# A change to a kernel

A Trainium2 kernel in raw Bass for eight cores. Each change is traced through the code before it is run; then its result is given, and at the end why.

## The reference

~~~python
import math
import jax, jax.numpy as jnp
from jax import lax
import numpy as np
D_MODEL = 1024
BATCH = 32
SEQ = 2048
DEPTH = 1
HEAD_DIM = 64
SB_HEADS = 8
DIL_GROUPS = ((128, 1), (512, 4), (2048, 16))
DIL_HEADS = 4
MEM_HEADS = 4
MEM_HEAD_DIM = 128
MEM_LEN = 256
N_BRANCHES = 3
D_FF = ((-(-8 * D_MODEL // 3) + 255) // 256) * 256
BLOCK = 128
ROPE_THETA = 10000.0
NORM_EPS = 1e-6
NEG_INF = -1e30
SB_W = SB_HEADS * HEAD_DIM
DIL_W = DIL_HEADS * HEAD_DIM
MEM_W = MEM_HEADS * MEM_HEAD_DIM
IN_SPLITS = (SB_W,) * 3 + (DIL_W,) * (3 * len(DIL_GROUPS)) + (MEM_W,)
D_IN = sum(IN_SPLITS)
kernel_name = 'hybrid_stickbreak_dilated_memory_block'
def rms_norm(x, g):
    xf = x.astype(jnp.float32)
    y = xf * lax.rsqrt(jnp.mean(xf * xf, axis=-1, keepdims=True) + NORM_EPS)
    return (y * g.astype(jnp.float32)).astype(x.dtype)
def rope(x, pos):
    dh = x.shape[-1]
    half = dh // 2
    inv_freq = ROPE_THETA ** (-jnp.arange(half, dtype=jnp.float32) * 2.0 / dh)
    ang = pos.astype(jnp.float32)[:, None] * inv_freq[None, :]
    cos = jnp.cos(ang)[None, :, None, :]
    sin = jnp.sin(ang)[None, :, None, :]
    xf = x.astype(jnp.float32)
    x1, x2 = xf[..., :half], xf[..., half:]
    return jnp.concatenate([x1 * cos - x2 * sin, x2 * cos + x1 * sin], axis=-1).astype(x.dtype)
def stick_breaking_attention(q, k, v):
    B, S, H, dh = q.shape
    scale = dh ** -0.5
    outs = []
    for i in range(S // BLOCK):
        t0 = i * BLOCK
        t1 = t0 + BLOCK
        z = jnp.einsum('bqhd,bkhd->bhqk', q[:, t0:t1], k[:, :t1]).astype(jnp.float32) * scale
        t_pos = t0 + jnp.arange(BLOCK)[:, None]
        s_pos = jnp.arange(t1)[None, :]
        causal = s_pos < t_pos
        log_beta = jax.nn.log_sigmoid(z)
        log_keep = jnp.where(causal, jax.nn.log_sigmoid(-z), 0.0)
        log_keep_after = lax.cumsum(log_keep, axis=3, reverse=True) - log_keep
        weight = jnp.where(causal, jnp.exp(log_beta + log_keep_after), 0.0)
        outs.append(jnp.einsum('bhqk,bkhd->bqhd', weight, v[:, :t1].astype(jnp.float32)))
    return jnp.concatenate(outs, axis=1).astype(q.dtype)
def banded_attention(q, k, v, span):
    N, L, H, dh = q.shape
    nb = -(-L // BLOCK)
    pad = nb * BLOCK - L
    padf = lambda t: jnp.pad(t, ((0, 0), (0, pad), (0, 0), (0, 0))).reshape(N, nb, BLOCK, H, dh)
    qb, kb, vb = padf(q), padf(k), padf(v)
    prev = lambda t: jnp.concatenate([jnp.zeros_like(t[:, :1]), t[:, :-1]], axis=1)
    kk = jnp.concatenate([prev(kb), kb], axis=2)
    vv = jnp.concatenate([prev(vb), vb], axis=2)
    s = jnp.einsum('nbqhd,nbkhd->nbhqk', qb, kk).astype(jnp.float32) * (dh ** -0.5)
    qi = jnp.arange(BLOCK)[:, None] + BLOCK
    kj = jnp.arange(2 * BLOCK)[None, :]
    dist = qi - kj
    band = (dist >= 0) & (dist <= span)
    has_prev = (jnp.arange(nb)[:, None, None] > 0) | (kj[None] >= BLOCK)
    valid = band[None] & has_prev
    s = jnp.where(valid[None, :, None], s, NEG_INF)
    m = jnp.max(s, axis=-1, keepdims=True)
    p = jnp.exp(s - m)
    den = jnp.sum(p, axis=-1, keepdims=True)
    o = jnp.einsum('nbhqk,nbkhd->nbhqd', p, vv.astype(jnp.float32)) / den
    lse = (m + jnp.log(den))[..., 0]
    o = o.transpose(0, 1, 3, 2, 4).reshape(N, nb * BLOCK, H, dh)[:, :L]
    lse = lse.transpose(0, 1, 3, 2).reshape(N, nb * BLOCK, H)[:, :L]
    return o, lse
def dilated_window_attention(q, k, v, window, dilation):
    B, S, H, dh = q.shape
    L = S // dilation
    def to_sub(t):
        return t.reshape(B, L, dilation, H, dh).transpose(0, 2, 1, 3, 4).reshape(B * dilation, L, H, dh)
    o, lse = banded_attention(to_sub(q), to_sub(k), to_sub(v), window // dilation)
    o = o.reshape(B, dilation, L, H, dh).transpose(0, 2, 1, 3, 4).reshape(B, S, H, dh)
    lse = lse.reshape(B, dilation, L, H).transpose(0, 2, 1, 3).reshape(B, S, H)
    return o, lse
def memory_cross_attention(q, k, v):
    s = jnp.einsum('bshd,bmhd->bhsm', q, k).astype(jnp.float32) * (q.shape[-1] ** -0.5)
    p = jax.nn.softmax(s, axis=-1)
    return jnp.einsum('bhsm,bmhd->bshd', p, v.astype(jnp.float32)).astype(q.dtype)
def setup_inputs(seed: int = 0) -> dict:
    key = jax.random.key(seed)
    ks = jax.random.split(key, 20)
    def w(k, shape, fan_in):
        return jax.random.normal(k, shape, jnp.float32) * (fan_in ** -0.5)
    def gain(k):
        return 1.0 + 0.05 * jax.random.normal(k, (DEPTH, D_MODEL), jnp.float32)
    return {
        'x': jax.random.normal(ks[0], (BATCH, SEQ, D_MODEL), jnp.float32),
        'mem': jax.random.normal(ks[1], (BATCH, MEM_LEN, D_MODEL), jnp.float32),
        'g_pre_mix': gain(ks[2]),
        'g_post_mix': gain(ks[3]),
        'g_pre_ffn': gain(ks[4]),
        'g_post_ffn': gain(ks[5]),
        'g_mem': gain(ks[6]),
        'w_in': w(ks[7], (DEPTH, D_MODEL, D_IN), D_MODEL),
        'w_mem_kv': w(ks[8], (DEPTH, D_MODEL, 2 * MEM_W), D_MODEL),
        'w_br_sb': w(ks[9], (DEPTH, SB_W, D_MODEL), SB_W),
        'w_br_dil': w(ks[10], (DEPTH, DIL_W, D_MODEL), DIL_W),
        'w_br_mem': w(ks[11], (DEPTH, MEM_W, D_MODEL), MEM_W),
        'w_gate': w(ks[12], (DEPTH, D_MODEL, N_BRANCHES * D_MODEL), D_MODEL),
        'b_gate': 0.02 * jax.random.normal(ks[13], (DEPTH, N_BRANCHES * D_MODEL), jnp.float32),
        'w_o': w(ks[14], (DEPTH, D_MODEL, D_MODEL), D_MODEL),
        'w_ffn_in': w(ks[15], (DEPTH, D_MODEL, 2 * D_FF), D_MODEL),
        'w_ffn_out': w(ks[16], (DEPTH, D_FF, D_MODEL), D_FF),
    }
def reference(x, mem, g_pre_mix, g_post_mix, g_pre_ffn, g_post_ffn, g_mem, w_in, w_mem_kv,
              w_br_sb, w_br_dil, w_br_mem, w_gate, b_gate, w_o, w_ffn_in, w_ffn_out):
    B, S, D = x.shape
    pos = jnp.arange(S)
    split_idx = [int(i) for i in np.cumsum(IN_SPLITS)[:-1]]
    n_g = len(DIL_GROUPS)
    for l in range(DEPTH):
        h = rms_norm(x, g_pre_mix[l])
        proj = jnp.einsum('bsd,de->bse', h, w_in[l])
        parts = jnp.split(proj, split_idx, axis=-1)
        heads = lambda t, n, dh: t.reshape(B, S, n, dh)
        q_a, k_a, v_a = (heads(t, SB_HEADS, HEAD_DIM) for t in parts[0:3])
        o_a = stick_breaking_attention(q_a, k_a, v_a).reshape(B, S, SB_W)
        outs, lses = [], []
        for g, (window, dilation) in enumerate(DIL_GROUPS):
            q_g, k_g, v_g = (heads(t, DIL_HEADS, HEAD_DIM) for t in parts[3 + 3 * g: 6 + 3 * g])
            o_g, lse_g = dilated_window_attention(rope(q_g, pos), rope(k_g, pos), v_g, window, dilation)
            outs.append(o_g)
            lses.append(lse_g)
        alpha = jax.nn.softmax(jnp.stack(lses, axis=0), axis=0)[..., None]
        o_b = jnp.sum(alpha * jnp.stack(outs, axis=0), axis=0).astype(x.dtype).reshape(B, S, DIL_W)
        q_c = heads(parts[3 + 3 * n_g], MEM_HEADS, MEM_HEAD_DIM)
        kv_m = jnp.einsum('bmd,de->bme', rms_norm(mem, g_mem[l]), w_mem_kv[l])
        k_m = kv_m[..., :MEM_W].reshape(B, MEM_LEN, MEM_HEADS, MEM_HEAD_DIM)
        v_m = kv_m[..., MEM_W:].reshape(B, MEM_LEN, MEM_HEADS, MEM_HEAD_DIM)
        o_c = memory_cross_attention(q_c, k_m, v_m).reshape(B, S, MEM_W)
        y_a = jnp.einsum('bse,ed->bsd', o_a, w_br_sb[l])
        y_b = jnp.einsum('bse,ed->bsd', o_b, w_br_dil[l])
        y_c = jnp.einsum('bse,ed->bsd', o_c, w_br_mem[l])
        gates = jax.nn.sigmoid(jnp.einsum('bsd,de->bse', h, w_gate[l]) + b_gate[l]).reshape(B, S, N_BRANCHES, D)
        merged = gates[:, :, 0] * y_a + gates[:, :, 1] * y_b + gates[:, :, 2] * y_c
        mix = jnp.einsum('bsd,de->bse', merged, w_o[l])
        x = x + rms_norm(mix, g_post_mix[l])
        h2 = rms_norm(x, g_pre_ffn[l])
        gu = jnp.einsum('bsd,df->bsf', h2, w_ffn_in[l])
        f = jax.nn.silu(gu[..., :D_FF]) * gu[..., D_FF:]
        f = jnp.einsum('bsf,fd->bsd', f, w_ffn_out[l])
        x = x + rms_norm(f, g_post_ffn[l])
    return x
~~~

## The kernel

This version passes the check below. Parts that the changes do not touch are left out, as marked.

~~~python
import contextlib
import numpy as np
import concourse.bass as bass
import concourse.mybir as mybir
from concourse.bass_utils import run_bass_kernel_spmd
F32 = mybir.dt.float32
BF16 = mybir.dt.bfloat16
I32 = mybir.dt.int32
AF = mybir.ActivationFunctionType
ALU = mybir.AluOpType
SEQ = 2048
D = 1024
MEM = 256
NCORES = 8
NTB = SEQ // 128
EPS = 1e-6
D_FF = 2816
NJ = D_FF // 128
T8 = 4096
MT = 8 * 384 + 10 * 128
OFF_XW = 0
OFF_VA = 8192
OFF_VB = 12288
OFF_YW = 18432
OFF_QC = 30720
OFF_KV = 34816
OFF_M = 43008
OFF_WO = OFF_M + 8 * MT
OFF_FI = OFF_WO + 2 * T8
OFF_FO = OFF_FI + 11 * T8
TOT = OFF_FO + NJ * 1024
assert TOT == 153600
C_COS = 0
C_SIN = 2048
C_GPM = 4096
C_GPF = 5120
C_GTPM = 6144
C_GTPF = 6152
C_GTMEM = 6160
C_BG = 6168
NCF = 6192
NCB = 1536
SH = 2048
class Sched:
    ENGS = ("pe", "act", "dve", "pool", "sp")
    EPOCH = 20000
    GRAN = {"ps": 2048, "small": 4}
    def __init__(self, tag=""):
        self.tag = tag
        self.ops = []
        self.lastw = {}
        self.readers = {}
        self.dma_cnt = {}
        self.dry = False
        self.cache = {}
        self.last = {}
    def split(self, sub, flag):
        fk = self.expand([flag])
        deps = {i for k, i in self.last.items() if not (isinstance(k, tuple) and k[1].startswith("cv"))}
        deps |= {self.lastw[k] for k in fk if k in self.lastw}
        for eng in self.ENGS:
            self.ops.append(dict(eng=eng, fn=None, deps=set(deps), dma=None, sig=None, need=False, sub=(sub, flag.bitcast(I32))))
# ... lines 63 to 91 left out
    def expand(self, xs):
        out = []
        for x in xs:
            if isinstance(x, (tuple, str)):
                out.append(x)
            else:
                out.extend(self.keys(x))
        return out
# ... lines 100 to 208 left out
class Jobs:
    def __init__(self):
        self.queue = []
        self.live = []
        self.t = 0
    def at(self, t, gen):
        self.queue.append((t, len(self.queue), gen))
        self.queue.sort(key=lambda q: q[:2])
    def tick(self):
        while self.queue and self.queue[0][0] <= self.t:
            self.live.append(self.queue.pop(0)[2])
        self.t += 1
        keep = []
        for g in self.live:
            if next(g, "end") != "end":
                keep.append(g)
        self.live = keep
    def drain(self):
        while self.queue or self.live:
            self.tick()
        self.t = 0
def build_program(nseq):
    nc = bass.Bass("TRN2", target_bir_lowering=False)
    x_d = nc.dram_tensor("x", [nseq * SEQ, D], F32, kind="ExternalInput").ap()
    mem_d = nc.dram_tensor("mem", [nseq * MEM, D], F32, kind="ExternalInput").ap()
    wall_d = nc.dram_tensor("wall", [128, TOT], F32, kind="ExternalInput").ap()
    cf_d = nc.dram_tensor("cf", [128, NCF + NCB], F32, kind="ExternalInput").ap()
    out_d = nc.dram_tensor("out", [nseq * SEQ, D], F32, kind="ExternalOutput").ap()
    wbf_d = nc.dram_tensor("wallbf", [128, TOT], BF16).ap()
    S = Sched()
    es = contextlib.ExitStack()
    with es:
        cf = es.enter_context(nc.sbuf_tensor("cf32", [128, NCF - SH], F32))
        cb = es.enter_context(nc.sbuf_tensor("cb16", [128, 2112], BF16))
        hT_t = es.enter_context(nc.sbuf_tensor("hT", [128, 8 * SEQ], BF16))
        small = es.enter_context(nc.sbuf_tensor("small", [128, 384], F32))
        kmt_t = es.enter_context(nc.sbuf_tensor("kmt", [128, 1024], BF16))
        vm_t = es.enter_context(nc.sbuf_tensor("vm", [128, 1024], BF16))
        AR = 76800
        arena = es.enter_context(nc.sbuf_tensor("arena", [128, AR], BF16))
        ps_t = es.enter_context(nc.psum_tensor("ps", [128, 8 * 512], F32))
        class Bk:
            def __init__(self, k):
                self.k = k
            def __getitem__(self, ix):
                p, c = ix
                a = 0 if c.start is None else c.start
                b = 512 if c.stop is None else c.stop
                return ps_t[p, self.k * 512 + a:self.k * 512 + b]
        ps = [Bk(k) for k in range(8)]
        def PB_(k, a=0, b=512):
            return ps_t[:, k * 512 + a:k * 512 + b]
        def A16(off, n):
            assert off + n <= AR
            return arena[:, off:off + n]
        def A32(off, n):
            assert off + 2 * n <= AR
            return arena[:, off:off + 2 * n].bitcast(F32)
        hT = hT_t[:, :].rearrange("p (k t) -> p k t", k=8)
        KMT = kmt_t[:, :].rearrange("p (k t) -> p k t", k=4)
        VM = vm_t[:, :].rearrange("p (k t) -> p k t", k=2)
# ... lines 270 to 282 left out
        mhalf = small[:, 255:256]
        def MM(out, lhsT, rhs, start, stop, **kw):
            S.add("pe", lambda e: e.matmul(out, lhsT=lhsT, rhs=rhs, start=start, stop=stop, **kw), r=[lhsT, rhs], w=[out])
        def TR(out, in_):
            S.add("pe", lambda e: e.transpose(out, in_, ident), r=[in_, ident], w=[out])
        def ACT(out, in_, func, **kw):
            aps = [v for k, v in kw.items() if k in ("bias", "scale") and not isinstance(v, (int, float))]
            acc = [kw["accum_out"]] if "accum_out" in kw else []
            S.add("act", lambda e: e.activation(out=out, in_=in_, func=func, **kw), r=[in_] + aps, w=[out] + acc)
        def DMA(out, in_, name, r=(), w=(), q="sp"):
            sb_r = [in_] if in_.tensor.name in SB else []
            sb_w = [out] if out.tensor.name in SB else []
            S.add(q, lambda e: e.dma_start(out=out, in_=in_), r=sb_r + list(r), w=sb_w + list(w), dma=name)
        SB = ("cf32", "cb16", "hT", "small", "kmt", "vm", "arena")
        def TT(eng, out, in0, in1, op):
            S.add(eng, lambda e: e.tensor_tensor(out=out, in0=in0, in1=in1, op=op), r=[in0, in1], w=[out])
        def TS(eng, out, in0, s1, op0, s2=None, op1=None):
            aps = [v for v in (s1, s2) if v is not None and not isinstance(v, (int, float))]
            if op1 is None:
                S.add(eng, lambda e: e.tensor_scalar(out=out, in0=in0, scalar1=s1, scalar2=None, op0=op0), r=[in0] + aps, w=[out])
            else:
                S.add(eng, lambda e: e.tensor_scalar(out=out, in0=in0, scalar1=s1, scalar2=s2, op0=op0, op1=op1), r=[in0] + aps, w=[out])
        def STT(out, in0, scalar, in1, op0, op1):
            S.add("dve", lambda e: e.scalar_tensor_tensor(out=out, in0=in0, scalar=scalar, in1=in1, op0=op0, op1=op1), r=[in0, scalar, in1], w=[out])
        def CP(eng, out, in_):
            if eng == "act":
                ACT(out, in_, AF.Copy)
            else:
                S.add(eng, lambda e: e.tensor_copy(out=out, in_=in_), r=[in_], w=[out])
        def MEMSET(eng, ap, val):
            S.add(eng, lambda e: e.memset(ap, val), w=[ap])
        def RECIP(out, in_):
            S.add("dve", lambda e: e.reciprocal(out=out, in_=in_), r=[in_], w=[out])
        class Ring:
            def __init__(self, items):
                self.items = list(items)
                self.i = 0
            def next(self):
                k = self.items[self.i % len(self.items)]
                self.i += 1
                return k
        class WRing:
            def __init__(self, offs, name):
                self.offs = list(offs)
                self.i = 0
                self.name = name
            def load(self, off, n):
                k = self.i % len(self.offs)
                self.i += 1
                v = A16(self.offs[k], n)
                DMA(v, wbf_d[:, off:off + n], f"{self.name}{k}", r=wbf_res(off, n))
                return v
        scol = Ring(range(0, 240, 8))
        def rstd(parts):
            c = scol.next()
            src = parts[0]
            if len(parts) == 2:
                TT("pool", small[:, c:c + 1], parts[0], parts[1], ALU.add)
                src = small[:, c:c + 1]
            TS("pool", small[:, c + 1:c + 2], src, 1.0 / D, ALU.mult, EPS, ALU.add)
            TT("pool", small[:, c + 2:c + 3], small[:, c + 1:c + 2], mhalf, ALU.pow)
            return small[:, c + 2:c + 3]
        MEMSET("pool", ones, 1.0)
        MEMSET("pool", negones, -1.0)
        MEMSET("pool", zeros, 0.0)
        MEMSET("pool", oz, 1.0)
        MEMSET("pool", oz[:, 64:128], 0.0)
        MEMSET("pool", mhalf, -0.5)
        def wkeys(off, n):
            assert off % 256 == 0 and n % 256 == 0
            return [("wbf", c_) for c_ in range(off // 256, (off + n) // 256)]
        def conv(off, n):
            S.add("pool", lambda e: e.dma_start(out=wbf_d[:, off:off + n], in_=wall_d[:, off:off + n]), w=wkeys(off, n), dma=f"cv{off}")
        def wbf_res(off, n):
            ks = wkeys(off, n)
            assert S.tag or all(k in S.lastw for k in ks)
            return ks
        def wfetch(view, off, n, name, s):
            if s == 0 and not general:
                DMA(view, wall_d[:, off:off + n], name + "p", q="pool")
                DMA(wbf_d[:, off:off + n], view, f"wb{off}", w=wkeys(off, n))
            else:
                DMA(view, wbf_d[:, off:off + n], name, r=wbf_res(off, n))
        XW = A16(38912, 2048)
        ypos_ = [0]
        def yload(s, off):
            k = ypos_[0] % 2
            ypos_[0] += 1
            v = A16(40960 + 2048 * k, 2048)
            wfetch(v, off, 2048, f"yr{k}", s)
            return v
        def xload_w(s, fc):
            wfetch(XW, OFF_XW + fc * 2048, 2048, "xw", s)
        def attention_prefetch(s):
            xload_w(s, 0)
            wv = [yload(s, OFF_VA), None]
            return wv, yload(s, OFF_VB)
        def attention_zero():
            MEMSET("dve", A16(45056, 4096), 0.0)
            MEMSET("pool", A16(51200, 4096), 0.0)
        OCT = A16(0, 8192).rearrange("p (k t) -> p k t", k=4)
        OBT = A16(8192, 4096).rearrange("p (k t) -> p k t", k=2)
        OAT = A16(12288, 8192).rearrange("p (k t) -> p k t", k=4)
        O_MG, O_WO, O_XT, O_TTB, O_HN = 45824, 62208, 70400, 74496, 22528
        MR = [26624, 35328, 30976]
        def memt(s):
            return A16(10240 if s == 0 else 60160, 2048).rearrange("p (k t) -> p k t", k=8)
        def norm_block(src, dst, gT_off, xt, hn, name, tbank, load=True):
            gT = cf[:, gT_off - SH:gT_off - SH + 8].unsqueeze(2).broadcast_to([128, 8, 128])
            c = scol.next()
            if load:
                DMA(xt, src, name)
                yield
            ACT(hn, xt, AF.Square, accum_out=small[:, c + 4:c + 5])
            rs = rstd([small[:, c + 4:c + 5]])
            yield
            TS("dve", hn, xt, rs, ALU.mult)
            yield
            psT = PB_(tbank).bitcast(BF16)
            for kc in range(8):
                TR(psT[:, kc * 128:(kc + 1) * 128], hn[:, kc * 128:(kc + 1) * 128])
            yield
            TT("dve", dst, psT.rearrange("p (k t) -> p k t", k=8), gT, ALU.mult)
        def x_block(s, tb, xo, ho, tbank):
            return norm_block(x_d[s * SEQ + tb * 128:s * SEQ + (tb + 1) * 128, :], hT[:, :, tb * 128:(tb + 1) * 128], C_GTPM,
                              A32(xo + (tb % 4) * 2048, 1024), A16(ho + (tb % 2) * 1024, 1024), f"x{tb % 4}", tbank)
        def mem_block(s, tb, xo, ho, tbank):
            return norm_block(mem_d[s * MEM + tb * 128:s * MEM + (tb + 1) * 128, :], memt(s)[:, :, tb * 128:(tb + 1) * 128], C_GTMEM,
                              A32(xo + (tb % 4) * 2048, 1024), A16(ho + (tb % 2) * 1024, 1024), f"x{tb % 4}", tbank)
        def kv_steps(s, ring, banks):
            MEMT = memt(s)
            wk = ring.load(OFF_KV, T8)
            for hc in range(4):
                k = banks.next()
                for kc in range(8):
                    c0 = (hc // 2) * 2048 + kc * 256 + (hc % 2) * 128
                    MM(PB_(k, 0, 256), wk[:, c0:c0 + 128], MEMT[:, kc, :], kc == 0, kc == 7)
                CP("act" if hc % 2 == 0 else "dve", KMT[:, hc, :], PB_(k, 0, 256))
                yield
            wv = ring.load(OFF_KV + T8, T8)
            for mb in range(2):
                k = banks.next()
                for p_ in range(2):
                    for kc in range(8):
                        c0 = p_ * 2048 + kc * 256
                        MM(PB_(k, p_ * 256, p_ * 256 + 256), MEMT[:, kc, mb * 128:(mb + 1) * 128], wv[:, c0:c0 + 256], kc == 0, kc == 7)
                CP("act" if mb % 2 == 0 else "dve", VM[:, mb, :], PB_(k))
                yield
        for general in (False, True):
            if general:
                TS("dve", small[:, 330:331], small[:, 320:321], 110.0, ALU.is_lt)
                main, S = S, Sched("g")
            xts = [A32(45056 + tb * 2048 if tb < 15 else 26624, 1024) for tb in range(16)]
            hns = [A16(20544 + b * 1024, 1024) for b in range(2)]
            def xload(tb):
                DMA(xts[tb], x_d[tb * 128:(tb + 1) * 128, :], f"x{tb}")
            late = [] if general else [(OFF_M + fo * MT, MT) for fo in range(8)] + [(OFF_WO + i * T8, T8) for i in range(13)]
            late += [] if general else [(OFF_FO + i * T8, min(T8, TOT - OFF_FO - i * T8)) for i in range(6)]
            order = list(range(15, -1, -1))
            cst32 = A32(0, NCB)
            for tb in order[:3]:
                xload(tb)
            if not general:
                DMA(cst32, cf_d[:, NCF:NCF + NCB], "c1")
                DMA(cf[:, C_GTPM - SH:NCF - SH], cf_d[:, C_GTPM:NCF], "c0")
            for tb in order[3:]:
                xload(tb)
            nextw = attention_prefetch(0)
            if not general:
                CP("dve", cb[:, 0:NCB], cst32)
            j0 = Jobs()
            for i, tb in enumerate(order):
                j0.at(i, norm_block(None, hT[:, :, tb * 128:(tb + 1) * 128], C_GTPM, xts[tb], hns[i % 2], None, 5 + i % 3, load=False))
            j0.drain()
            if not general:
                DMA(cf[:, 0:4096], cf_d[:, 0:4096], "c2")
            m0 = Jobs()
            for tb in range(2):
                m0.at(tb, norm_block(mem_d[tb * 128:(tb + 1) * 128, :], memt(0)[:, :, tb * 128:(tb + 1) * 128], C_GTMEM, xts[tb], hns[tb], f"x{tb}", 5 + tb))
            m0.drain()
            attention_zero()
            for s in range(nseq):
                yb = Ring((4, 5, 6, 7, 3))
                VA0, VB0 = 20480, 26624
                XQZ = A16(45056, 4096).rearrange("p (e t) -> p e t", e=2)
                XK = A16(49152, 2048)
                YQZ = A16(51200, 4096).rearrange("p (e t) -> p e t", e=2)
                YK = A16(55296, 2048)
                EX = A32(57344, 768).rearrange("p (e t) -> p e t", e=2)
                SPB = [A16(58880 + i * 768, 768).rearrange("p (e t) -> p e t", e=2) for i in range(3)]
                WV = A16(61184, 768).rearrange("p (e t) -> p e t", e=2)
                XB16 = [A16(61952 + i * 512, 512) for i in range(2)]
                T1 = [A32(62976 + i * 1024, 512) for i in range(2)]
                T2 = [A32(65024 + i * 1024, 512) for i in range(2)]
                PBB = [A16(67072 + i * 512, 512) for i in range(3)]
                ND = A32(68608, 4096).rearrange("p (a t) -> p a t", a=2)
                QCT = [A16(10240 + i * 512, 512) for i in range(2)]
                CTMP = [18432, 18432] if general else [18432, 38912]
                ring = WRing(MR, "mr")
                cscale = float(128 ** -0.5)
                NMIN = 52
                nmin = 0
                SLOTS = [ps_t[:, 2 * 512 + q * 128:2 * 512 + (q + 1) * 128] for q in range(4)]
                MEMSET("pool", A16(VA0, 6144).rearrange("p (b c) -> p b c", c=192)[:, :, 64:128], 0.0)
                MEMSET("dve", PB_(2), 0.0)
                def proj(w, n, j, rhs_of, k):
                    for kc in range(8):
                        MM(PB_(k), w[:, kc * n + j:kc * n + j + 128], rhs_of(kc), kc == 0, kc == 7)
                def xa_step(fc, kb, i):
                    nonlocal nmin
                    n = 128 * min(3, NTB - kb)
# ... lines 494 to 518 left out
                    for e_ in range(2):
                        lv = A16(VA0 + (2 * kb + fc % 2) * 192 + e_ * 64, 128)
                        for q, m, cnt in runs:
                            MM(ps_t[:, 1024 + q * 128:1024 + (q + cnt) * 128], lv, wv[:, e_, m * 128:(m + cnt) * 128], False, True, skip_group_check=True)
                    if 1 <= kb <= NTB - 3:
                        k = yb.next()
                        MM(PB_(k, 0, 256), ones, sp[:, :, 256:384], True, True)
                        c = 256 + nmin
                        nmin += 1
                        S.add("dve", lambda e, c=c, k=k: e.tensor_reduce(out=small[:, c:c + 1], in_=PB_(k, 0, 256), axis=mybir.AxisListType.X, op=ALU.min), r=[PB_(k, 0, 256)], w=[small[:, c:c + 1]])
                    if kb == 0:
                        CP("dve", OAT[:, fc, 0:384], ps_t[:, 1024:1024 + 384])
                        MEMSET("dve", ps_t[:, 1024:1024 + 384], 0.0)
                    elif kb <= NTB - 3:
                        CP("dve", OAT[:, fc, (kb + 2) * 128:(kb + 3) * 128], SLOTS[(kb + 2) % 4])
                        MEMSET("dve", SLOTS[(kb + 2) % 4], 0.0)
                def xp_tile(fc, which, tc):
                    k = yb.next()
                    tsl = slice(tc * 512, (tc + 1) * 512)
                    proj(XW[:, which * 1024:(which + 1) * 1024], 128, 0, lambda kc: hT[:, kc, tsl], k)
                    if which == 0:
                        TS("dve", XQZ[0:64, 0, tsl], ps[k][0:64, :], 0.125, ALU.mult)
                        ACT(XQZ[64:128, 1, tsl], ps[k][64:128, :], AF.Copy, scale=0.125)
                    else:
                        CP("dve", XK[:, tsl], PB_(k))
                    return
                    yield
                def v_group(w, toks, off, padded):
                    k = yb.next()
                    for b in range(2):
                        for kc in range(8):
                            MM(PB_(k, b * 256, b * 256 + 256), hT[:, kc, toks[b]], w[:, kc * 256:kc * 256 + 256], kc == 0, kc == 7)
                    if padded:
                        for e_ in range(2):
                            dst = A16(off, 768).rearrange("p (b c) -> p b c", c=192)[:, :, e_ * 128:e_ * 128 + 64]
                            CP("dve" if e_ == 0 else "act", dst, PB_(k).rearrange("p (b c) -> p b c", c=128)[:, :, e_ * 64:e_ * 64 + 64])
                    else:
                        CP("dve", A16(off, 512), PB_(k))
                    return
                    yield
                DILS = (1, 4, 16)
                def tok(g, blk):
                    dil = DILS[g]
                    nb = NTB // dil
                    t0 = (blk % nb) * 128 * dil + blk // nb
                    return slice(t0, t0 + 127 * dil + 1, dil)
                def yp_tile(w, g, which, tc, i):
                    tsl = slice(tc * 512, (tc + 1) * 512)
                    k = yb.next()
# ... lines 568 to 606 left out
                def yb_final(hp):
                    for t2 in range(2):
                        tsl = slice(t2 * 1024, (t2 + 1) * 1024)
                        ACT(ND[:, 1, tsl], ND[:, 1, tsl], AF.Ln)
                        ACT(ND[:, 1, tsl], ND[:, 1, tsl], AF.Exp, scale=-1.0)
                        TT("dve", OBT[:, hp, tsl], ND[:, 0, tsl], ND[:, 1, tsl], ALU.mult)
                        yield
                def qc_tile(w, h, tc, u, base):
                    PCB = [A16(base + i * 512, 512) for i in range(2)]
                    LNB = A32(base + 1024, 512)
                    k = yb.next()
                    tsl = slice(tc * 512, (tc + 1) * 512)
                    proj(w, 256, (h % 2) * 128, lambda kc: hT[:, kc, tsl], k)
                    CP("dve", QCT[u % 2], PB_(k))
                    yield
                    for mb in range(2):
                        k = yb.next()
                        MM(PB_(k), KMT[:, h, mb * 128:(mb + 1) * 128], QCT[u % 2], True, True)
                        ACT(PCB[mb], PB_(k), AF.Exp, scale=cscale)
                    yield
                    kd, ko = yb.next(), yb.next()
                    for mb in range(2):
                        MM(PB_(kd), ones, PCB[mb], mb == 0, mb == 1)
                    for mb in range(2):
                        MM(PB_(ko), VM[:, mb, h * 128:(h + 1) * 128], PCB[mb], mb == 0, mb == 1)
                    ACT(LNB, PB_(kd), AF.Ln)
                    ACT(LNB, LNB, AF.Exp, scale=-1.0)
                    TT("dve", OCT[:, h, tsl], PB_(ko), LNB, ALU.mult)
                def kv_group(w, piece, part):
                    k = yb.next()
                    M0 = memt(0)
                    if piece < 2:
                        hc = 2 * piece + part
                        for kc in range(8):
                            MM(PB_(k, 0, 256), w[:, kc * 256 + part * 128:kc * 256 + part * 128 + 128], M0[:, kc, :], kc == 0, kc == 7)
                        CP("dve", KMT[:, hc, :], PB_(k, 0, 256))
                    else:
                        for kc in range(8):
                            MM(PB_(k, 0, 256), M0[:, kc, part * 128:(part + 1) * 128], w[:, kc * 256:(kc + 1) * 256], kc == 0, kc == 7)
                        CP("dve", VM[:, part, (piece - 2) * 256:(piece - 1) * 256], PB_(k, 0, 256))
                    return
                    yield
                st = dict(xa_next=0, ya_next=0, va=[0, 0], xp=[0] * 4, yp=[0] * 6, vb=[0] * 3, ca=0)
                live = []
                def start(kind, gen, done=None):
                    if next(gen, "end") != "end":
                        live.append((kind, gen, done))
                    elif done:
                        done()
                def alive(kind):
                    return any(k == kind for k, g, d in live)
                xq = []
                def add_xp(fc):
                    for n_, tc in enumerate((3, 2, 1, 0)):
                        for which in range(2):
                            lim = (fc - 1) * 16 + (15 if tc == 0 else 15 - (4 * tc - 2)) + 1
                            first = n_ == 0 and which == 0
                            def act(fc=fc, which=which, tc=tc, first=first):
                                start("xp", xp_tile(fc, which, tc))
                                st["xp"][fc] += 1
                                if st["xp"][fc] == 8 and fc < 3:
                                    xload_w(s, fc + 1)
                            xq.append((lambda lim=lim: st["xa_next"] >= lim, act))
                wva, w_first = nextw
                def va_act(j, b2):
                    def act():
                        toks = [slice((2 * b2 + b) * 128, (2 * b2 + b + 1) * 128) for b in range(2)]
                        start("va", v_group(wva[j], toks, VA0 + b2 * 768, True))
                        st["va"][j] += 1
                    return act
                if general:
                    st["xa_next"] = 64
                add_xp(0)
                x0 = list(xq)
                del xq[:]
                for n_ in range(4):
                    xq += x0[2 * n_:2 * n_ + 2]
                    for b2 in (7 - 2 * n_, 6 - 2 * n_):
                        xq.append((lambda: True, va_act(0, b2)))
                add_xp(1)
                add_xp(2)
                add_xp(3)
                if general:
                    del xq[:]
                    st["xp"] = [8] * 4
                    st["va"] = [8, 8]
                units = []
                USEQ = [(0, 0), (0, 1), (0, 2), (1, 0), (1, 2), (1, 1)]
                ycnt = [0]
                def vb_unit(g):
                    def acts(w):
                        return [lambda b2=b2: (start("vb", v_group(w, [tok(g, 2 * b2 + b) for b in range(2)], VB0 + g * 4096 + b2 * 512, False)),
                                               st["vb"].__setitem__(g, st["vb"][g] + 1)) for b2 in range(8)]
                    units.append((None, OFF_VB + g * 2048, acts))
                def yp_unit(u):
                    hp, g = USEQ[u]
                    def acts(w):
                        def one(which, tc):
                            def done():
                                st["yp"][u] += 1
                            ycnt[0] += 1
                            start("rope", yp_tile(w[:, which * 1024:(which + 1) * 1024], g, which, tc, ycnt[0]), done)
                        return [lambda which=which, tc=tc: one(which, tc) for tc in range(4) for which in range(2)]
                    units.append((u, OFF_YW + (hp * 3 + g) * 2048, acts))
                def qc_unit(h2):
                    def acts(w):
                        def one(h, tc):
                            def done():
                                st["ca"] += 1
                            base = CTMP[1] if st["xp"][3] == 8 else CTMP[0]
                            start("ca", qc_tile(w, h, tc, (h * 4 + tc), base), done)
                        return [lambda h=h, tc=tc: one(h, tc) for h in (2 * h2, 2 * h2 + 1) for tc in range(4)]
                    units.append((None, OFF_QC + h2 * 2048, acts))
                def kv_unit(piece):
                    def acts(w):
                        return [lambda part=part: start("kv", kv_group(w, piece, part)) for part in range(2)]
                    units.append((None, OFF_KV + piece * 2048, acts))
                def va_unit():
                    def acts(w):
                        wva[1] = w
                        return [va_act(1, b2) for b2 in range(7, -1, -1)]
                    units.append(("va", OFF_VA + 2048, acts))
                vb_unit(0)
                yp_unit(0)
                vb_unit(1)
                yp_unit(1)
                vb_unit(2)
                if not general:
                    va_unit()
                yp_unit(2)
                if s == 0:
                    for p_ in range(4):
                        kv_unit(p_)
                qc_unit(0)
                yp_unit(3)
                yp_unit(4)
                qc_unit(1)
                yp_unit(5)
                loaded = [w_first]
                def load_unit(i):
                    if i < len(units) and i == len(loaded):
                        loaded.append(yload(s, units[i][1]))
                ypos = [-1, []]
                def y_ok():
                    tag = units[ypos[0]][0]
                    if tag == "va":
                        return st["xa_next"] >= 32 and (st["va"][1] > 0 or not alive("xa"))
                    if tag is None or tag == 0:
                        return True
                    tc = (8 - len(ypos[1])) // 2
                    g = USEQ[tag - 1][1]
                    need = (min(16, 4 * tc + 5), min(16, 4 * tc + 8), 16)[g]
                    return st["ya_next"] >= 16 * (tag - 1) + need
                def y_pick():
                    if not ypos[1]:
                        i = ypos[0] + 1
                        if i >= len(units):
                            return None
                        load_unit(i)
                        ypos[1] = units[i][2](loaded[i])
                        load_unit(i + 1)
                        ypos[0] = i
                    return ypos[1].pop(0) if y_ok() else None
                first = []
                def pick():
                    if xq and xq[0][0]():
                        return xq.pop(0)[1]
                    return y_pick()
                def xa_ok():
                    i = st["xa_next"]
                    if i >= 64:
                        return False
# ... lines 779 to 787 left out
                def ya_ok():
                    i = st["ya_next"]
                    if i >= 96:
                        return False
                    u = i // 16
                    g = USEQ[u][1]
                    need = (2 * (i % 16 // 4 + 1), 2 * (i % 16 // 4 + 1), 8)[g]
                    return old["yp"][u] >= need and st["vb"][g] == 8 and not alive("fin") and not (u == 3 and st["fin"] == 0)
                st["fin"] = 0
                last_xa = -2
                old = dict(xp=[0] * 4, yp=[0] * 6)
                t = 0
                while True:
                    g = pick()
                    if g is None and not live and st["xa_next"] >= 64 and st["ya_next"] >= 96 and st["fin"] == 2:
                        break
                    now = list(live)
                    if g is not None:
                        g()
                    if s == 0 and late and t >= 8 and t % 4 == 0:
                        conv(*late.pop(0))
                    t += 1
                    for kind in ("rope", "xa", "ca", "ya", "fin"):
                        for it in now:
                            if it[0] == kind:
                                if next(it[1], "end") == "end":
                                    live.remove(it)
                                    if it[2]:
                                        it[2]()
                    if t - last_xa >= 2 and xa_ok():
                        last_xa = t
                        i = st["xa_next"]
                        start("xa", xa_step(i // 16, 15 - i % 16, i))
                        st["xa_next"] += 1
                    for _ in range(2):
                        if ya_ok():
# ... lines 824 to 839 left out
                def stick_general():
                    xb = Ring(range(4))
                    QTAF = A16(43840, 2048)
                    KTAF = A16(45888, 2048)
                    VAF = A16(47936, 2048).rearrange("p (k t) -> p k t", k=16)
                    GW = [A16(49984 + i * 1024, 1024) for i in range(3)]
                    E32 = [A32(53056 + i * 1024, 512) for i in range(3)]
                    SP = [A16(56128 + i * 512, 512) for i in range(3)]
                    WB = [A16(57664 + i * 512, 512) for i in range(3)]
                    SACC = [[A16(59200 + (e_ * 2 + pp) * 512, 512) for pp in range(2)] for e_ in range(2)]
                    KO = 4
# ... lines 851 to 900 left out
                            def a_exp(u):
                                kx, lo, ti = ust[u]
                                ACT(E32[ti][:, lo:512], ps[kx][:, lo:512], AF.Exp)
                            def a_ln(u):
                                kx, lo, ti = ust[u]
                                ACT(SP[ti][:, lo:512], E32[ti][:, lo:512], AF.Ln, bias=1.0)
# ... lines 907 to 922 left out
                            def a_expw(u):
                                kx, lo, ti = ust[u]
                                ACT(WB[ti][:, lo:512], ps[kx][:, lo:512], AF.Exp)
                            def a_pv(u):
                                kb, e_ = ulist[u]
                                kx, lo, ti = ust[u]
                                MM(ps[ko][e_ * 64:(e_ + 1) * 64, lo:512], VAF[:, kb, e_ * 64:(e_ + 1) * 64], WB[ti][:, lo:512], False, kb == 0, skip_group_check=True)
# ... lines 930 to 956 left out
                MG = A16(O_MG, 16384).rearrange("p (h k t) -> p h k t", h=2, k=8)
                WO = A16(O_WO, 8192).rearrange("p (a c) -> p a c", a=2)
                SG = [A32(39680, 512), A32(40704, 512)]
                MA = [A32(41728, 512), A32(42752, 512)]
                MU = [A32(43776, 512), A32(44800, 512)]
# ... lines 962 to 1041 left out
                FT = A16(0, NJ * 512).rearrange("p (k t) -> p k t", k=NJ)
                fr = WRing([45824, 49920, 39680], "fr")
                SL = [A32(43776 + i * 1024, 512) for i in range(2)]
                XO, HO = 62208, 22528
# ... lines 1046 to 1124 left out
        for sc in [S] + subs:
            sc.finalize()
            for en in S.ENGS:
                for ep in range(sc.nepoch[en]):
                    if sc.cnt[en]:
                        semtab[("eng", sc.tag + en, ep)] = es.enter_context(nc.semaphore(f"s_{sc.tag}{en}_{ep}"))
            for name in sc.dma_cnt:
                semtab[("dma", sc.tag + name)] = es.enter_context(nc.semaphore(f"d_{sc.tag}{name}"))
        block = es.enter_context(nc.Block())
        @block.tensor
        def _(e):
            S.emit("pe", e, semtab)
        @block.scalar
        def _(e):
            S.emit("act", e, semtab)
        @block.vector
        def _(e):
            S.emit("dve", e, semtab)
        @block.gpsimd
        def _(e):
            S.emit("pool", e, semtab)
        @block.sync
        def _(e):
            S.emit("sp", e, semtab)
    return nc, len(S.ops)
def _t8(w):
    return w.reshape(8, 128, 512).transpose(1, 0, 2).reshape(128, 4096)
def _tk(w):
    return w.reshape(8, 128, -1).transpose(1, 0, 2).reshape(128, -1)
# ... lines 1154 to 1156 left out
    for fc in range(4):
# ... lines 1158 to 1178 left out
        tiles.append(np.concatenate([gpart, bpart], axis=1))
# ... lines 1180 to 1222 left out
_CACHE = {}
def _get_program(nseq, dbg=False):
    key = (nseq, dbg)
    if key not in _CACHE:
        _CACHE[key] = build_program(nseq)[0]
    return _CACHE[key]
def kernel(**inputs):
# ... lines 1230 to 1232 left out
    B = x.shape[0]
# ... lines 1234 to 1249 left out
~~~

## The check

Each version is built for the chip and then run in the instruction-level simulator with its race detector on. The run must end, and the outputs must be finite and agree with the reference within bounds. A version can fail by a data race, a semaphore race, a deadlock, NaN or inf, wrong values, a read of memory that it has not written, or a refusal by the build. The simulator fills memory that was never written with NaN and refuses most reads of bytes that still belong to an earlier tile.

## Change 1, to the kernel above

~~~diff
--- before.py
+++ after.py
@@ -360,7 +360,7 @@
         def wfetch(view, off, n, name, s):
             if s == 0 and not general:
                 DMA(view, wall_d[:, off:off + n], name + "p", q="pool")
-                DMA(wbf_d[:, off:off + n], view, f"wb{off}", w=wkeys(off, n))
+                DMA(wbf_d[:, off:off + n], view, "wb" + name, w=wkeys(off, n))
             else:
                 DMA(view, wbf_d[:, off:off + n], name, r=wbf_res(off, n))
         XW = A16(38912, 2048)
@@ -398,7 +398,7 @@
             yield
             TS("dve", hn, xt, rs, ALU.mult)
             yield
-            psT = PB_(tbank).bitcast(BF16)
+            psT = PB_(tbank() if callable(tbank) else tbank).bitcast(BF16)
             for kc in range(8):
                 TR(psT[:, kc * 128:(kc + 1) * 128], hn[:, kc * 128:(kc + 1) * 128])
             yield
@@ -432,35 +432,32 @@
             if general:
                 TS("dve", small[:, 330:331], small[:, 320:321], 110.0, ALU.is_lt)
                 main, S = S, Sched("g")
-            xts = [A32(45056 + tb * 2048 if tb < 15 else 26624, 1024) for tb in range(16)]
-            hns = [A16(20544 + b * 1024, 1024) for b in range(2)]
-            def xload(tb):
-                DMA(xts[tb], x_d[tb * 128:(tb + 1) * 128, :], f"x{tb}")
+            homes = [16384, 18432, 30720, 32768, 34816, 36864, 51200, 53248, 55296] + [61952 + 2048 * b for b in range(7)]
+            hns = [A16(20544 + b * 1024, 1024) for b in range(4)]
             late = [] if general else [(OFF_M + fo * MT, MT) for fo in range(8)] + [(OFF_WO + i * T8, T8) for i in range(13)]
             late += [] if general else [(OFF_FO + i * T8, min(T8, TOT - OFF_FO - i * T8)) for i in range(6)]
             order = list(range(15, -1, -1))
-            cst32 = A32(0, NCB)
-            for tb in order[:3]:
-                xload(tb)
+            cst32 = A32(26624, NCB)
             if not general:
-                DMA(cst32, cf_d[:, NCF:NCF + NCB], "c1")
+                DMA(cst32[:, 0:128], cf_d[:, NCF:NCF + 128], "c1")
                 DMA(cf[:, C_GTPM - SH:NCF - SH], cf_d[:, C_GTPM:NCF], "c0")
-            for tb in order[3:]:
-                xload(tb)
-            nextw = attention_prefetch(0)
-            if not general:
-                CP("dve", cb[:, 0:NCB], cst32)
+            p1_done = [0]
+            def p1_block(i, tb):
+                yield from norm_block(None, hT[:, :, tb * 128:(tb + 1) * 128], C_GTPM, A32(homes[i], 1024), hns[i % 4], None, lambda: yb.next(), load=False)
+                p1_done[0] += 1
             j0 = Jobs()
             for i, tb in enumerate(order):
-                j0.at(i, norm_block(None, hT[:, :, tb * 128:(tb + 1) * 128], C_GTPM, xts[tb], hns[i % 2], None, 5 + i % 3, load=False))
-            j0.drain()
+                DMA(A32(homes[i], 1024), x_d[tb * 128:(tb + 1) * 128, :], f"x{i}")
+                j0.at(i, p1_block(i, tb))
+                if i == 5 and not general:
+                    DMA(cst32[:, 128:NCB], cf_d[:, NCF + 128:NCF + NCB], "c3")
             if not general:
                 DMA(cf[:, 0:4096], cf_d[:, 0:4096], "c2")
-            m0 = Jobs()
+                CP("dve", cb[:, 0:128], cst32[:, 0:128])
             for tb in range(2):
-                m0.at(tb, norm_block(mem_d[tb * 128:(tb + 1) * 128, :], memt(0)[:, :, tb * 128:(tb + 1) * 128], C_GTMEM, xts[tb], hns[tb], f"x{tb}", 5 + tb))
-            m0.drain()
-            attention_zero()
+                j0.at(16 + tb, norm_block(mem_d[tb * 128:(tb + 1) * 128, :], memt(0)[:, :, tb * 128:(tb + 1) * 128], C_GTMEM, A32(homes[tb], 1024), hns[tb], f"m{tb}", lambda: yb.next()))
+            MEMSET("dve", A16(45056, 4096), 0.0)
+            nextw = None
             for s in range(nseq):
                 yb = Ring((4, 5, 6, 7, 3))
                 VA0, VB0 = 20480, 26624
@@ -535,7 +532,7 @@
                 def xp_tile(fc, which, tc):
                     k = yb.next()
                     tsl = slice(tc * 512, (tc + 1) * 512)
-                    proj(XW[:, which * 1024:(which + 1) * 1024], 128, 0, lambda kc: hT[:, kc, tsl], k)
+                    proj(XWS[fc][:, which * 1024:(which + 1) * 1024], 128, 0, lambda kc: hT[:, kc, tsl], k)
                     if which == 0:
                         TS("dve", XQZ[0:64, 0, tsl], ps[k][0:64, :], 0.125, ALU.mult)
                         ACT(XQZ[64:128, 1, tsl], ps[k][64:128, :], AF.Copy, scale=0.125)
@@ -656,6 +653,8 @@
                 def alive(kind):
                     return any(k == kind for k, g, d in live)
                 xq = []
+                def p1_ok(n):
+                    return s > 0 or p1_done[0] >= n
                 def add_xp(fc):
                     for n_, tc in enumerate((3, 2, 1, 0)):
                         for which in range(2):
@@ -665,8 +664,24 @@
                                 start("xp", xp_tile(fc, which, tc))
                                 st["xp"][fc] += 1
                                 if st["xp"][fc] == 8 and fc < 3:
-                                    xload_w(s, fc + 1)
-                            xq.append((lambda lim=lim: st["xa_next"] >= lim, act))
+                                    if s == 0 and fc == 0:
+                                        xload_w(s, 2)
+                                    elif s > 0 or fc == 2:
+                                        xload_w(s, fc + 1)
+                            xq.append((lambda lim=lim, tc=tc: st["xa_next"] >= lim and p1_ok(16 - 4 * tc), act))
+                if s == 0:
+                    yb = Ring((4, 5, 6, 7, 3))
+                    for _ in range(2):
+                        j0.tick()
+                    nextw = attention_prefetch(0)
+                    XWS = [XW, A16(14336, 2048), XW, XW]
+                    for _ in range(2):
+                        j0.tick()
+                    if not general:
+                        CP("dve", cb[:, 128:NCB], cst32[:, 128:NCB])
+                    wfetch(XWS[1], OFF_XW + 2048, 2048, "xx", 0)
+                else:
+                    XWS = [XW] * 4
                 wva, w_first = nextw
                 def va_act(j, b2):
                     def act():
@@ -682,7 +697,7 @@
                 for n_ in range(4):
                     xq += x0[2 * n_:2 * n_ + 2]
                     for b2 in (7 - 2 * n_, 6 - 2 * n_):
-                        xq.append((lambda: True, va_act(0, b2)))
+                        xq.append((lambda b2=b2: p1_ok(16 - 2 * b2), va_act(0, b2)))
                 add_xp(1)
                 add_xp(2)
                 add_xp(3)
@@ -691,6 +706,7 @@
                     st["xp"] = [8] * 4
                     st["va"] = [8, 8]
                 units = []
+                kvw = [A16(p_ * 2048, 2048) for p_ in range(4)]
                 USEQ = [(0, 0), (0, 1), (0, 2), (1, 0), (1, 2), (1, 1)]
                 ycnt = [0]
                 def vb_unit(g):
@@ -717,10 +733,10 @@
                             start("ca", qc_tile(w, h, tc, (h * 4 + tc), base), done)
                         return [lambda h=h, tc=tc: one(h, tc) for h in (2 * h2, 2 * h2 + 1) for tc in range(4)]
                     units.append((None, OFF_QC + h2 * 2048, acts))
-                def kv_unit(piece):
+                def kv_unit():
                     def acts(w):
-                        return [lambda part=part: start("kv", kv_group(w, piece, part)) for part in range(2)]
-                    units.append((None, OFF_KV + piece * 2048, acts))
+                        return [lambda piece=piece, part=part: start("kv", kv_group(w[piece], piece, part)) for piece in range(4) for part in range(2)]
+                    units.append((None, None, acts))
                 def va_unit():
                     def acts(w):
                         wva[1] = w
@@ -735,8 +751,7 @@
                     va_unit()
                 yp_unit(2)
                 if s == 0:
-                    for p_ in range(4):
-                        kv_unit(p_)
+                    kv_unit()
                 qc_unit(0)
                 yp_unit(3)
                 yp_unit(4)
@@ -745,7 +760,7 @@
                 loaded = [w_first]
                 def load_unit(i):
                     if i < len(units) and i == len(loaded):
-                        loaded.append(yload(s, units[i][1]))
+                        loaded.append(kvw if units[i][1] is None else yload(s, units[i][1]))
                 ypos = [-1, []]
                 def y_ok():
                     tag = units[ypos[0]][0]
@@ -758,6 +773,8 @@
                     need = (min(16, 4 * tc + 5), min(16, 4 * tc + 8), 16)[g]
                     return st["ya_next"] >= 16 * (tag - 1) + need
                 def y_pick():
+                    if not p1_ok(16):
+                        return None
                     if not ypos[1]:
                         i = ypos[0] + 1
                         if i >= len(units):
@@ -804,7 +821,14 @@
                     now = list(live)
                     if g is not None:
                         g()
-                    if s == 0 and late and t >= 8 and t % 4 == 0:
+                    if s == 0 and j0 is not None:
+                        j0.tick()
+                        if not j0.queue and not j0.live:
+                            j0 = None
+                            MEMSET("pool", A16(51200, 4096), 0.0)
+                            for p_ in range(4):
+                                wfetch(kvw[p_], OFF_KV + p_ * 2048, 2048, f"kw{p_}", 0)
+                    if s == 0 and late and t >= 20 and t % 4 == 0:
                         conv(*late.pop(0))
                     t += 1
                     for kind in ("rope", "xa", "ca", "ya", "fin"):
~~~

### Trace

1. The diff, in order.
- `wfetch`: the write-back semaphore becomes `"wb" + name` instead of `f"wb{off}"`.
- `norm_block`: `tbank` may be a callable that yields a PSUM bank.
- Preamble: 16 `homes` replace `xts`; `hns` grows from 2 to 4 buffers at 20544 + 1024b; `cst32` moves to 26624; `j0.drain()`, `m0` and `attention_zero()` go. The p1 blocks are queued in `j0`, mem blocks at 16 and 17.
- `xp_tile` reads `XWS[fc]`; `p1_ok` gates are added to `xq` and `y_pick`.
- Inside the `s` loop: four `j0.tick()` calls, the prefetch and the "xx" fetch into 14336.
- `kv_unit` becomes one unit over `kvw` at 0..8192.
- Main loop: `j0.tick()` on each trip, then the pool memset of 51200 and the "kw" fetches; `late` starts at t 20.

2. Semaphore sharing. Can two write-backs named "wbyr0" be in flight together? The Trainium skill's DMA page warns that two in-flight DMAs on one semaphore can satisfy each other's wait. "yr0" always names the view at 40960. A second `DMA(view, wall_d...)` into it is a write after the first write-back's read, and the second write-back reads what that load wrote. Each write-back therefore follows the previous one's completion. "xw" likewise always names 38912, while "xx" and "kw0".."kw3" run once. The new names are serial through their views.

3. Constants. `cst32` occupies 26624..29696. The identity part is loaded by "c1" and copied by `CP("dve", cb[:, 0:128], ...)` before any tick, so it precedes every `TR`. The rest is loaded by "c3" and copied after four ticks, before the first loop trip. VB for g = 0 starts at 26624, but `y_pick` waits for `p1_ok(16)`, after that copy. `general` skips the copies, since `cb` is already filled. This closes.

4. PSUM banks. `yb` exists before the first tick: the ring is built at the top of the `s` loop. A p1 block transposes into bank k in one tick and reads it with `TT` in the next. Between the two, the pick and a running `xa_step` take at most one bank each, out of five banks. No bank comes round early in the opening trips.

5. `XWS[1]` at 14336..16384 is the OAT slice for fc = 1. Is it overwritten before `xp_tile(1, ...)` has read it? The last xp tiles of fc 1 have `lim` = 16. OAT for fc 1 is first written at kb = 13, step i = 18, and steps start at least two trips apart. The two tiles are picked as soon as `xa_next` reaches 16. `xa_ok` is partly left out, but this spacing leaves room. The reload `xload_w(s, 2)` after fc 0 and fc 3 after fc 2 give XW the right slices.

6. Homes. 61952 + 6·2048 + 2048 = 76288, below 76800. 51200..57344 is YQZ and YK, zeroed after `j0` ends, while the first yp unit follows eight vb acts. 16384 and 18432 lie in OAT for fc 2 and 3, used much later. This closes.

7. `hns` cover 20544..24640, and `VA0` is 20480 with 6144 elements. Which writes come last there? The `s` loop contains, near its top,
`MEMSET("pool", A16(VA0, 6144).rearrange("p (b c) -> p b c", c=192)[:, :, 64:128], 0.0)`.
Formerly `j0.drain()` and `m0.drain()` stood before the loop, so this memset came after every use of `hns`. Now the first `j0.tick()` stands further down the same loop body, after the memset.

8. By hand for i = 0: its first tick emits `ACT(hn, xt, AF.Square, ...)` into 20544..21568, and the next emits `TS("dve", hn, xt, rs, ALU.mult)` there. The pad of block 0 is 20480 + 64..128 = 20544..20608, exactly the first 64 elements of `hns[0]`. The pad of block 1 is 20736..20800, also inside. The four buffers reach 4160 elements into VA, so the pads of blocks 0 to 20 are overwritten with normalised x, and block 21's pad (24576..24640) as well.

9. Does anything zero them again? `v_group` with `padded` writes only `[:, :, e_ * 128:e_ * 128 + 64]`, columns 0..64 and 128..192 of each 192. No printed line writes columns 64..128 afterwards within this pass. The scheduler orders accesses in emission order, so the late writes are obeyed rather than reported as a race.

10. Who reads the pads? `lv = A16(VA0 + (2 * kb + fc % 2) * 192 + e_ * 64, 128)`. For e_ = 0 the stationary operand is V of head 0 followed by the pad; for e_ = 1 it is the pad followed by V of head 1. Both go with `start` False into the same slot, which relies on zero pads to keep the heads on separate partitions. With pads of normalised x, head 1's weights times hn are added to head 0's output and vice versa, for kb from 0 to about 10. The product is finite and of V's own size.

11. The V data itself. Four ticks precede the loop, so block i starts at trip i − 4 and `p1_done` before trip t is t + 1. xp tc 3 goes at t = 3, 4; va b2 = 7, 6 at 5, 6; xp tc 2 at 7, 8; va b2 = 5, 4 at 9, 10. Block 15 starts at trip 11 and writes `hns[3]`, 23616..24640. VA for b2 = 4 is 23552..24320 and for b2 = 5 is 24320..25088. V already written for tokens of blocks 8 to 11 is thus overwritten too, since `p1_ok(6)` and `p1_ok(8)` do not protect that space.

12. The mem blocks at ticks 16 and 17 write `hns[0]` and `hns[1]` at trips 13 to 15, before va b2 = 1, 0 at 17, 18. V there survives; the pads do not.

13. Weighing: the pad corruption is certain on every schedule, since it follows from emission order. The overwritten V is a second effect of the same overlap. Everything stays finite and written, and the accesses are ordered, so no race, NaN or unwritten read is expected first. The stick-breaking branch gets order-one errors that feed `merged` and the output. The forecast is finite but wrong values.

Verdict before the run: it gives wrong values (chance of passing: 4 in 100).

### Result

The version gave wrong values.

~~~text
output 0 (32, 2048, 1024): relative error 3.020e-01 (under 2e-2 is asked for); farthest at (16, 552, 657): -1.4468796253204346 for 7.3337883949279785
~~~

## Trying a fix

Steps 7 to 11 found this fault. The message's relative error 3.020e-01, against 2e-2, fits normalised x in the zero pads and over finished V through `hns` at 20544; the worst entry, -1.4468796253204346 for 7.3337883949279785 at (16, 552, 657), is finite. A repair can keep `hns` outside VA.

~~~diff
--- before.py
+++ after.py
@@ -434,5 +434,5 @@
                 main, S = S, Sched("g")
             homes = [16384, 18432, 30720, 32768, 34816, 36864, 51200, 53248, 55296] + [61952 + 2048 * b for b in range(7)]
-            hns = [A16(20544 + b * 1024, 1024) for b in range(4)]
+            hns = [A16(b * 1024, 1024) for b in range(4)]
             late = [] if general else [(OFF_M + fo * MT, MT) for fo in range(8)] + [(OFF_WO + i * T8, T8) for i in range(13)]
             late += [] if general else [(OFF_FO + i * T8, min(T8, TOT - OFF_FO - i * T8)) for i in range(6)]
~~~

The four buffers now take 0..4096, clear of VA, `homes`, XW, `memt(0)` and OAT. The region's next printed user is `kvw`, fetched only after `j0` has no block left; OCT is written later still. Both the pads and V stay intact, and no space is added. The risk is a second fault hidden by the first, such as a bank of `yb` coming round between `TR` and `TT`, or a left-out line using 0..4096. Both look unlikely. Chance of passing: 88 in 100.

The patched version passed the check.

The pass confirms that moving `hns` to 0..4096 cures the fault. The whole change stays, its overlap included, and no order is added. No printed line shows another place to mend. The run does not test the `yb` or `XWS[1]` hunks alone, so their spacing is unproven beyond this schedule, and the patched version was not run on a chip.

## Why change 1 failed

The rule comes from the code: `lv` needs zeros in columns 64..128 of every 192, and VA must not share bytes with live `hns` once its pads are zeroed or its V is written. In the starting kernel `j0.drain()` and `m0.drain()` protected the place: all `hns` work ended before the pad `MEMSET` and the first V. A chip would execute the same ordered writes and be wrong too.

The trace in hindsight. Steps 7 to 10 decided it: the pads are overwritten after their zeroing.

Step 11, "tokens of blocks 8 to 11": the overwrite ends at 24640, so V is hit for token blocks 8 to 10; block 11 starts at 24704.

Step 12, "V there survives": false for b2 = 2, written to 22016..22784 at trip 14. The second mem block writes `hns[1]` (21568..22592) in trips 14 and 15, after that act, so V of token block 4 is lost whole and that of block 5 in its first half (22400..22592). What lands there is normalised `mem`, not the normalised x that the try's opening and steps 8 and 10 name; after trip 15 the pads under `hns[0]` and `hns[1]` hold it too.

The trace also missed the reverse clobber: at trip 9 the act with b2 = 5 writes V from 24320, and later in that trip block i = 11 (tb 4) transposes `hns[3]`, 23616..24640. So part of `hT` for tokens 512..639 takes V values. The farthest error is at such a token; that this clobber sets it is only likely. Another omission is that only s = 0 suffers: later passes zero the pads with `j0` finished.

Step 5 rested on the spacing, not on the left-out `xa_ok`. Step 6, "YQZ and YK, zeroed": the `MEMSET` covers 51200..55296, which is YQZ alone; no printed line zeroes YK at 55296..57344.

To carry over. When drained set-up work is moved to overlap a loop body, recompute every scratch range it uses against what that body zeroes once and fills, in emission order and in both directions.
